# A change to a kernel

A Trainium2 kernel in raw Bass. Each change is traced through the code before it is run; then its result is given, and at the end why.

## The inputs

From the reference program:

~~~python
D_MODEL = 1024
BATCH = 1
SEQ = 256
DEPTH = 2
CHUNK = 64
Q_BLOCK = 128
ROPE_THETA = 10000.0
EPS = 1e-6
A_HEADS = 4
A_HEAD_DIM = 64
A_V_DIM = 2 * A_HEAD_DIM
B_HEADS = 8
B_KV_HEADS = 2
B_HEAD_DIM = 64
WINDOW = 128
WINDOW_CHUNKS = WINDOW // CHUNK
A_Q = A_HEADS * 2 * A_HEAD_DIM
A_K = A_HEADS * 2 * A_HEAD_DIM
A_V = A_HEADS * A_V_DIM
B_Q = B_HEADS * B_HEAD_DIM
B_K = B_KV_HEADS * B_HEAD_DIM
B_V = B_KV_HEADS * B_HEAD_DIM
L0_IN = A_Q + A_K + A_V + B_Q + B_K + B_V
L0_OUT = A_V + B_Q
L0_SPLIT = (A_Q, A_Q + A_K, A_Q + A_K + A_V, A_Q + A_K + A_V + B_Q,
            A_Q + A_K + A_V + B_Q + B_K)
C_HEADS = 16
C_Q_RANK = 256
C_KV_RANK = 128
C_NOPE = 64
C_ROPE = 32
C_V = 64
C_QK = C_NOPE + C_ROPE
C_IN = C_Q_RANK + C_KV_RANK + C_ROPE
C_OUT = C_HEADS * C_V
D_FF = 2816
N_EXPERTS = 8
TOP_K = 2
D_FF_EXPERT = 3584
kernel_name = "hybrid_diff_swa_mla_moe_trunk"
_drawn_inputs = setup_inputs
def setup_inputs(seed: int = 0) -> dict:
    key = jax.random.key(seed)
    ks = jax.random.split(key, 32)
    def w(k, shape, fan_in):
        return jax.random.normal(k, shape, jnp.float32) * fan_in ** -0.5
    def gain(k, n):
        return 1.0 + 0.05 * jax.random.normal(k, (n,), jnp.float32)
    return {
        "x": jax.random.normal(ks[0], (BATCH, SEQ, D_MODEL), jnp.float32),
        "l0_norm_attn": gain(ks[1], D_MODEL),
        "l0_w_in": w(ks[2], (D_MODEL, L0_IN), D_MODEL),
        "l0_a_q_norm": gain(ks[3], A_HEAD_DIM),
        "l0_a_k_norm": gain(ks[4], A_HEAD_DIM),
        "l0_a_lambda": 0.1 * jax.random.normal(ks[5], (4, A_HEAD_DIM), jnp.float32),
        "l0_a_subln": gain(ks[6], A_V_DIM),
        "l0_b_q_norm": gain(ks[7], B_HEAD_DIM),
        "l0_b_k_norm": gain(ks[8], B_HEAD_DIM),
        "l0_b_sinks": 0.5 * jax.random.normal(ks[9], (B_HEADS,), jnp.float32),
        "l0_w_out": w(ks[10], (L0_OUT, D_MODEL), L0_OUT),
        "l0_norm_ffn": gain(ks[11], D_MODEL),
        "l0_ffn_w_gu": w(ks[12], (D_MODEL, 2 * D_FF), D_MODEL),
        "l0_ffn_w_down": w(ks[13], (D_FF, D_MODEL), D_FF),
        "l1_norm_attn": gain(ks[14], D_MODEL),
        "l1_c_w_in": w(ks[15], (D_MODEL, C_IN), D_MODEL),
        "l1_c_q_lora_norm": gain(ks[16], C_Q_RANK),
        "l1_c_kv_lora_norm": gain(ks[17], C_KV_RANK),
        "l1_c_w_uq": w(ks[18], (C_Q_RANK, C_HEADS * C_QK), C_Q_RANK),
        "l1_c_w_ukv": w(ks[19], (C_KV_RANK, C_HEADS * (C_NOPE + C_V)), C_KV_RANK),
        "l1_c_q_norm": gain(ks[20], C_QK),
        "l1_c_k_norm": gain(ks[21], C_QK),
        "l1_c_w_out": w(ks[22], (C_OUT, D_MODEL), C_OUT),
        "l1_norm_ffn": gain(ks[23], D_MODEL),
        "l1_router": w(ks[24], (D_MODEL, N_EXPERTS), D_MODEL),
        "l1_exp_w_gu": w(ks[25], (N_EXPERTS, D_MODEL, 2 * D_FF_EXPERT), D_MODEL),
        "l1_exp_w_down": w(ks[26], (N_EXPERTS, D_FF_EXPERT, D_MODEL), D_FF_EXPERT),
    }
def setup_inputs(seed=0):
    import zlib
    import numpy as np
    out = dict(_drawn_inputs(seed))
    spreads = {}
    factors = {'l0_b_q_norm': 4.691,
     'l0_b_k_norm': 4.711,
     'l0_b_sinks': 8.0,
     'l1_c_q_lora_norm': 3.955,
     'l1_c_kv_lora_norm': 3.08,
     'l1_c_q_norm': 8.0,
     'l1_c_k_norm': 4.146}
    for name, (base, spread) in spreads.items():
        noise = np.random.default_rng([zlib.crc32(name.encode()), seed]).standard_normal(out[name].shape)
        drawn = base * np.exp(spread * noise) if base else spread * noise
        out[name] = __import__('jax').numpy.asarray(drawn.astype(out[name].dtype))
    for name, factor in factors.items():
        out[name] = (out[name] * factor).astype(out[name].dtype)
    return out
~~~

## The kernel

This version passes the check below. Parts that the changes do not touch are left out, as marked.

~~~python
import math
import numpy as np
import concourse.bass as bass
from concourse import mybir
from contextlib import ExitStack
P = 128
D = 1024
SEQ = 256
NT = SEQ // P
KC = D // P
CHUNK = 64
EPS = 1e-6
# ... lines 13 to 26 left out
COLS = 512
# ... lines 28 to 30 left out
def dense_pieces(name, rows, cols, order=None):
    out = []
    for n in order or range(-(-cols // COLS)):
        w = min(COLS, cols - n * COLS)
# ... lines 35 to 42 left out
IN0 = [("w_in0", IN0_ORDER[0], c0, c1, COLS) for c0, c1 in ((0, 1), (1, 2), (2, 4), (4, 6), (6, 8))] + IN0[2:]
# ... lines 44 to 47 left out
OUT1 = dense_pieces("w_out1", D, D)
def ffn_pieces():
    out, chunks = [], [(k, min(COLS, FF - k * COLS)) for k in range(-(-FF // COLS))]
    def down(k, w):
        return [("ffn_d", k, j, min(j + 2, w // P), w) for j in range(0, w // P, 2)]
    for k, w in chunks:
        step = PIECE // w
        for kind in ("ffn_g", "ffn_u"):
            out += [(kind, k, c, c + step, w) for c in range(0, KC, step)]
        if k:
            out += down(k - 1, COLS)
    return out + down(*chunks[-1])
FFN = ffn_pieces()
FFN_CHUNKS = -(-FF // COLS)
def transposes_act(k, c1):
    return k + 1 < FFN_CHUNKS and c1 == (2 if k + 2 == FFN_CHUNKS else 4)
GROUP = 32
SETS = 3
CHUNKS_DN = 4
def expert_order():
    order = [("gu", k, c) for k in range(2) for c in range(KC)]
    order += [("d", 0, m) for m in range(CHUNKS_DN)]
    order += [("gu", 2, c) for c in range(KC)]
    order += [("d", 1, m) for m in range(CHUNKS_DN)]
    order += [("gu", 3, c) for c in range(KC // 2)]
    order += [("d", 2, m) for m in range(CHUNKS_DN)]
    return order + [("d", 3, m) for m in range(CHUNKS_DN // 2)]
EXP = expert_order()
NU = len(EXP)
HOMES = 15
LOOP_HOMES = 14
NG = 3
CAP = NG * GROUP
GROUPS_AT = (3, 2, 3, 3, 2, 3, 3, 2)
RANK_AT = (4, 0, 1, 5, 2, 3, 6)
PASSES = 3
assert len(UQ) == SLOTS and NU % LOOP_HOMES == 0
assert min(GROUPS_AT[0], NG) * GROUP + (PASSES - 1) * CAP >= SEQ
assert SEQ * 2 // 5 <= 64 + (PASSES - 1) * CAP
TRANSFERS = [1] * NU
SLOT0 = [GROUP * sum(GROUPS_AT[:i]) for i in range(NE + 1)]
RUNS = ((0, 1), (1, 2), (2, 4), (4, 5), (5, 7), (7, 8))
BLOCK0 = (0, 128, 256, 384, 512, 608, SLOT0[NE])
SCATTER_AT = {2: 0, 3: 1, 5: 2, 6: 3, 7: 4}
MARKS = NT * len(RUNS)
GATHER_AT = {0: (1, 2), 1: (2, 4), 3: (4, 6), 5: (6, 8)}
GATHERS = {0: (0, 1)} | {i0: (i0, i1) for i0, i1 in GATHER_AT.values()}
def block_of(slot):
    b = max(b for b in range(len(BLOCK0) - 1) if BLOCK0[b] <= slot)
    return b, slot - BLOCK0[b]
def gather_banks(i0, i1):
    if i0 == 0:
        return 4, 5
    return (0, 1) if SLOT0[i1] - SLOT0[i0] <= 128 else (0, 1, 2, 7)
def gathered_through(i):
    return sum(len(gather_banks(*ij)) for i0, ij in GATHERS.items() if i0 <= i)
def gather_of(i):
    return max(i0 for i0 in GATHERS if i0 <= i)
def groups_before(p, i):
    if p == 0:
        return sum(GROUPS_AT[:i])
    return sum(GROUPS_AT) + NG * (NE * (p - 1) + i)
GU_BANKS = ((0, 1, 2), (6, 0, 1), (0, 1, 2), (0, 1, 2))
def bank_user(k, g, ng):
    uses = [(kk, gg) for kk in range(k) for gg in range(ng) if GU_BANKS[kk][gg] == GU_BANKS[k][g]]
    return uses[-1] if uses else None
def scatters_before(p, i):
    if p == 0:
        return 4 * sum(at < i for at in SCATTER_AT) + (4 if i > NE else 0)
    return 4 * len(SCATTER_AT) + 4 + 4 * (NE + 1) * (p - 1) + 4 * i
def main_transfers(i, n):
    last = i * NU + n
    return sum(TRANSFERS[k % NU] for k in range(last % HOMES, last + 1, HOMES))
def loop_transfers(n):
# ... lines 122 to 128 stand in the diff
SLAB = 16512
HI_AHEAD = (3, 4, 6)
LO_AHEAD = (5, 6)
U0 = len(STREAM)
HOME_OF = [14] + [(U0 - RING + i) % RING for i in range(RING)]
for _i in range(SLOTS):
    HOME_OF += [RING + (U0 - SLOTS + _i) % SLOTS, RING + SLOTS + (U0 - SLOTS + _i) % SLOTS]
HOME_OF += [12, 13]
assert len(HOME_OF) == HOMES and len(set(HOME_OF)) == HOMES
def first(pieces):
    return STREAM.index(pieces[0])
def piece_floats(piece):
    return PIECE if piece[0].startswith("ffn_d") else (piece[3] - piece[2]) * piece[4]
X_NORM0, X_MERGE0, X_NORM1 = 0, 4, 8
X_FFN = 12
X_NORM2 = X_FFN + NT * FFN_CHUNKS
X_LORA = X_NORM2 + 4
X_MERGE1 = X_LORA + 2
X_NORM3 = X_MERGE1 + 4
X_ACT = NT * FFN_CHUNKS
MAIN_LANDED = [sum(TRANSFERS[k % NU] for k in range(h, NE * NU, HOMES)) for h in range(HOMES)]
F_OUT0, F_UP, F_FFN, F_IN1, F_UKV, F_UQ, F_OUT1 = 1, 2, 3, 6, 7, 8, 9
GAIN_AT = {"w_in0": 0, "ffn_g": KC, "ffn_u": KC, "w_in1": 2 * KC, "w_uq": 4 * KC, "w_ukv": 4 * KC + 2}
G_MOE, N_GAINS = 3 * KC, 4 * KC + 3
def piece_halves(u):
    name, _, c0, c1, w = STREAM[u]
    n = piece_floats(STREAM[u])
    if name not in GAIN_AT:
        return ((0, n // 2, None),), ((n // 2, n, None),)
    g = GAIN_AT[name] + c0
    if c1 - c0 == 1:
        m = n // 2 if n == PIECE else n
        return tuple(((o, o + m, g),) for o in range(0, n, m))
    mid = (c1 - c0) // 2
    return tuple(tuple(((c - c0) * w, (c - c0 + 1) * w, g + c - c0) for c in part)
                 for part in (range(c0, c0 + mid), range(c0 + mid, c1)))
def half_of(u, o):
    return 2 * u + 2 if len(piece_halves(u)) == 1 or o >= piece_halves(u)[1][0][0] else 2 * u + 1
R_NORM0, R_QK0, R_SUB, R_NORM1, R_NORM2, R_LORA, R_KQ1, R_NORM3 = 0, 2, 10, 12, 14, 16, 18, 22
R_COLS = [1, 1] + [n for n in IN0_HEADS for _ in range(NT)] + [4, 4, 1, 1, 1, 1, 2, 2, 16, 16, 16, 16, 1, 1]
R_OFF = [sum(R_COLS[:i]) for i in range(len(R_COLS))]
def build(nc, A):
    f32, f32r, i32 = mybir.dt.float32, mybir.dt.float32r, mybir.dt.int32
    ALU, ACT, AX = mybir.AluOpType, mybir.ActivationFunctionType, mybir.AxisListType
    ctx = ExitStack()
    with ctx:
        def sb(name, shape, dt=f32):
            return ctx.enter_context(nc.sbuf_tensor(name, shape, dt))
        def sem(name):
            return ctx.enter_context(nc.semaphore(name))
        sb("slab", [P, 15 * PIECE])
        def placed(name, shape, dt, k):
            return nc.alloc_sbuf_tensor_at(name, shape, dt, offset=SLAB + int(k * 4 * PIECE))
        ring = placed("ring", [P, RING, PIECE], f32, 0)
        w_hi = placed("w_hi", [P, SLOTS, PIECE], f32r, RING)
        w_lo = placed("w_lo", [P, SLOTS, PIECE], f32r, RING + SLOTS)
        homes = placed("homes", [P, 15, PIECE], f32, 0)
        x = sb("x_res", [P, NT, D])
        h = sb("h_tok", [P, NT, D])
        hT_hi = placed("hT_hi", [P, KC, SEQ], f32r, 12)
        hT_lo = placed("hT_lo", [P, KC, SEQ], f32r, 13)
        aT_hi = placed("aT_hi", [P, 4, SEQ], f32r, 14)
        aT_lo = placed("aT_lo", [P, 4, SEQ], f32r, 14.5)
        ident = sb("ident", [P, P])
        stat = sb("stat", [P, sum(R_COLS)])
        neg_half = sb("neg_half", [P, 26])
        subln = sb("subln", [P, A_VD])
        sinks = sb("sinks", [P, 2, B_HEADS])
        small = sb("small", [P, 2, 32])
        q_scale = sb("q_scale", [P, 2, NT, 16])
        k_rope = sb("k_rope", [P, NT, 68])
        rinv = sb("rinv", [P, NT, 16])
        lam = sb("lam", [P, 8])
        rw = sb("rw", [P, KC, NE])
# ... lines 203 to 229 left out
        qkT0 = arena2[:, 0:13 * SEQ].rearrange("p (s n) -> p s n", s=13)
        qT1 = arena2[:, 0:16 * SEQ].rearrange("p (s n) -> p s n", s=16)
        kT1 = arena2[:, 16 * SEQ:32 * SEQ].rearrange("p (s n) -> p s n", s=16)
        z1 = arena2[:, 16 * SEQ:16 * SEQ + NT * C_IN].rearrange("p (t n) -> p t n", t=NT)
        x_cols = arena2[:, 4864:4864 + KC * SEQ].rearrange("p (c n) -> p c n", c=KC)
        logits_T = arena2[:, 6912:6912 + SEQ]
        idle = arena2[:, 0:COLS]
# ... lines 237 to 262 left out
        PS = ctx.enter_context(nc.psum_tensor("PS", [P, 8, COLS], f32))
        def bank(b):
            return PS[:, b, :]
# ... lines 266 to 280 left out
        dve_step = sem("dve_step")
# ... lines 282 to 300 left out
        scored = sem("scored")
# ... lines 302 to 355 left out
        def _(sp):
# ... lines 357 to 400 left out
            def store(p):
                for q in range(4):
                    t, c = q % 2, slice(q // 2 * COLS, (q // 2 + 1) * COLS)
# ... lines 404 to 407 left out
            most = sp.value_load(nmax_i[0:1, 0:1], min_val=0, max_val=SEQ)
# ... lines 409 to 503 left out
        def _(a):
# ... lines 505 to 539 left out
            def attention(s0, kind, ahead, i0):
                def exps(i):
# ... lines 542 to 544 left out
                    if i >= 2:
                        a.wait_ge(probs_transposed, s0 + 2 * i - 2)
                        if kind == "C":
                            a.wait_ge(probs_summed, i - 1)
                    sm = small[:, i % 2, :]
                    if kind == "AB" and j >= 2:
                        a.activation(sm[:, 16:20], sm[:, 12:16], ACT.Exp)
                    for s in range(2):
                        for m in range(2):
                            o, c = 2 * m + s, 4 * j + 2 * s + m
                            ins = a.activation(probs[:, i % 2, s, m, 0:nk],
                                               bank(6 * (i % 2) + m)[:, s * SEQ:s * SEQ + nk], ACT.Exp,
                                               bias=sm[:, 4 + o:5 + o], scale=q_scale[:, 0, t, c:c + 1],
                                               accum_out=sm[:, 8 + o:9 + o] if kind == "AB" else None)
                        ins.then_inc(exp_done, 1)
                def copy_probs(j):
                    t, p = j // 8, j % 8
                    nb = (t + 1) * (1 if kind == "AB" and p < 4 else 2)
# ... lines 563 to 568 left out
                    if kind == "AB" and p == 5:
# ... lines 570 to 605 left out
            for i, (_, n, c0, c1, w) in enumerate(IN0):
                def task():
                    q = IN0_ORDER.index(n)
                    for t in range(NT):
                        if q == 0:
                            a.wait_ge(rstd_ready, R_NORM0 + t + 1)
                        dst, src = z[:, t, n * COLS:n * COLS + w], bank((4 + 2 * q + t) % 8)[:, 0:w]
                        if n * COLS == ZB_Q:
# ... lines 614 to 616 left out
                    if q < 4:
                        a.wait_ge(evacuated, 2 * q + 2)
                        for t in range(NT):
# ... lines 620 to 622 left out
                            a.activation(sq[:, t * COLS:t * COLS + m], z[:, t, n * COLS:n * COLS + m], ACT.Square)\
# ... lines 624 to 640 left out
            attention(0, "AB", range(len(IN0) - LATE, len(IN0)), X_MERGE0)
# ... lines 642 to 653 left out
            for i, (name, k, c0, c1, w) in enumerate(FFN):
# ... lines 655 to 667 left out
                def acts():
                    if name == "ffn_u":
                        split_act(0, w)
                    else:
                        split_act(k + 1, min(COLS, FF - (k + 1) * COLS))
# ... lines 673 to 722 left out
            def query_copies(t):
# ... lines 724 to 729 left out
                for n in range(3):
                    a.activation(q1[t][:, n * COLS:(n + 1) * COLS], bank(4 * t + n), ACT.Copy,
# ... lines 732 to 761 left out
            attention(16, "C", [first(UQ) + i for i in range(len(UQ))], X_MERGE1)
# ... lines 763 to 850 left out
            most = a.value_load(nmax_i[0:1, 0:1], min_val=0, max_val=SEQ)
# ... lines 852 to 859 left out
        def _(v):
# ... lines 861 to 914 left out
            def attention(s0, kind, ahead, i0):
                def front(i):
# ... lines 917 to 924 left out
                    if kind == "AB" and j >= 2:
# ... lines 926 to 940 left out
                def back(i):
# ... lines 942 to 946 left out
                    if kind == "C":
# ... lines 948 to 966 left out
                    if kind == "AB" and j == 3:
                        v.wait_ge(squared, 11 + t)
                        mean_square(R_SUB + t, 1.0 / A_VD)
                def final(t, g):
                    v.wait_ge(pv_done, s0 + 8 * t + 4 * g + 4)
                    if kind == "AB" and g:
# ... lines 973 to 975 left out
                    elif kind == "AB":
# ... lines 977 to 989 left out
                for j in range(8):
# ... lines 991 to 999 left out
                    if j % 4 == (2 if kind == "C" else 3):
# ... lines 1001 to 1006 left out
            def add_residual(t, n, b):
                xs = x[:, t, n * COLS:(n + 1) * COLS]
# ... lines 1009 to 1020 left out
            v.memset(idle, 0.0).then_inc(idle_set, 1)
# ... lines 1022 to 1045 left out
            def chunk_heads(t, q):
                n = IN0_ORDER[q]
                return z[:, t, n * COLS:n * COLS + IN0_HEADS[q] * HD]
            for i, (_, n, c0, c1, w) in enumerate(IN0):
                def task():
# ... lines 1051 to 1056 left out
                    for t in range(NT):
                        r = R_QK0 + 2 * q + t
                        v.wait_ge(squared, 3 + 2 * q + t)
                        link(v.tensor_reduce(stat[:, R_OFF[r]:R_OFF[r] + nh],
                                             sq[:, t * COLS:t * COLS + nh * HD].rearrange("p (s n) -> p s n", n=HD),
# ... lines 1062 to 1090 left out
            attention(0, "AB", range(len(IN0) - LATE, len(IN0)), X_MERGE0)
# ... lines 1092 to 1110 left out
            for i, (name, k, c0, c1, w) in enumerate(FFN):
# ... lines 1112 to 1129 left out
                def acts():
                    split_act(k + 1, min(COLS, FF - (k + 1) * COLS))
# ... lines 1132 to 1232 left out
            attention(16, "C", [first(UQ) + i for i in range(len(UQ))], X_MERGE1)
# ... lines 1234 to 1244 left out
            v.tensor_copy(logits_T, bank(4)[:, 0:SEQ]).then_inc(logits_out, 1)
# ... lines 1246 to 1277 left out
            def add_scattered(n, b, e=None):
                v.wait_ge(scattered, per(n + 1, e, 4))
                xs = x[:, n % 2, n % 4 // 2 * COLS:(n % 4 // 2 + 1) * COLS]
# ... lines 1281 to 1357 left out
            def expert(p, i, e, ng):
# ... lines 1359 to 1363 left out
                def turned(k):
                    if p or i or k:
                        v.wait_ge(aT_ready, per(4 * gb + ng * k, e, 4 * NG))
                for k in range(SETS):
                    turned(k)
                    for g in range(ng + 2):
                        if g < ng:
                            v.wait_ge(gate_ready, per(hb + ng * k + g + 1, e, 4 * NG))
                            silu_first(k, g)
                        if 0 < g <= ng:
                            v.wait_ge(half_silu, per(hb + ng * k + g, e, 4 * NG))
                            silu_second(k, g - 1)
                        if g > 1:
                            turn(k, g - 2, 256)
                    if k == 0 and (p or i in SCATTER_AT):
                        for q in range(4):
                            add_scattered(scatters_before(p, i) + q, ADD_BANKS[q], e)
                for g in range(ng):
                    v.wait_ge(odd_copied, per(gb + g + 1, e, NG))
                    v.tensor_tensor(gate[0:64, g, :], gate[0:64, g, :], PS[0:64, GU_BANKS[SETS][g], :], ALU.add)\
                        .then_inc(set3_added, 1)
                turned(SETS)
                for g in range(ng + 2):
                    if g < ng:
                        v.wait_ge(gate_ready, per(hb + ng * SETS + g + 1, e, 4 * NG))
                        v.scalar_tensor_tensor(out=aux[GROUP:64, g, :], in0=aux[0:GROUP, g, :], scalar=1.0,
                                               in1=gate[0:GROUP, g, :], op0=ALU.add, op1=ALU.mult)\
                            .then_inc(half_silu, 1)
                    if 0 < g <= ng:
                        v.wait_ge(half_silu, per(hb + ng * SETS + g, e, 4 * NG))
                        for j in range(4):
                            c = slice(P * j, P * (j + 1))
                            ins = v.scalar_tensor_tensor(out=act_exp[GROUP * j:GROUP * (j + 1), g - 1, 0:P],
                                                         in0=aux[GROUP:64, g - 1, c], scalar=0.5,
                                                         in1=gate[GROUP:64, g - 1, c], op0=ALU.mult, op1=ALU.mult)
                        ins.then_inc(act_ready, 1)
                    if g > 1:
                        turn(SETS, g - 2, P)
                for n in range(2):
                    for g in range(ng):
                        if n == 0:
                            v.wait_ge(y_odd, per(gb + g + 1, e, NG))
                        b, o = (0, GROUP * g) if p else block_of(SLOT0[i] + GROUP * g)
                        r = slice(GROUP * n, GROUP * (n + 1))
                        v.tensor_tensor(y_blocks[b % 2][o:o + GROUP, n * COLS:(n + 1) * COLS], aux[r, g, :],
                                        PS[r, 3 + g, :], ALU.add).then_inc(y_ready, 1)
            def add_last(p):
                for q in range(4):
                    add_scattered(scatters_before(p + 1, 0) - 4 + q, LAST_BANKS[q])
            for i in range(NE):
                expert(0, i, None, GROUPS_AT[i])
            add_last(0)
            most = v.value_load(nmax_i[0:1, 0:1], min_val=0, max_val=SEQ)
            with v.If(most > 0):
                for p in range(1, PASSES):
                    v.wait_ge(stored, 64 * p)
                    v.memset(y_exp, 0.0).then_inc(y_ready, 1)
                    if p == 1:
                        v.tensor_tensor(sorted_te, sorted_te, bc(caps, 1, NT), ALU.subtract).then_inc(router_step, 1)
                    else:
                        v.tensor_scalar(sorted_slot, sorted_slot, -float(CAP), None, ALU.add).then_inc(router_step, 1)
                    v.wait_ge(router_step, p + 1)
                    mark_slots_loop(p)
                    with v.Fori(0, NE - 1) as e:
                        expert(p, 0, e, NG)
                    expert(p, 0, NE - 1, NG)
                    add_last(p)
        @block.tensor
        def _(pe):
            def product(out, xh, xl, wh, wl, start, stop):
                pe.matmul(out, xh, wh, start=start, stop=False)
                pe.matmul(out, xh, wl, start=False, stop=False)
                return pe.matmul(out, xl, wh, start=False, stop=stop)
            def keep_clock(b, n):
# ... lines 1438 to 1446 stand in the diff
                    ins = pe.transpose(bank(b)[:, c * P:(c + 1) * P], src[:, t, cc * P:(cc + 1) * P], ident[:, :])
                ins.then_inc(transposed, 1)
            def piece_wait(u, o):
                pe.wait_ge(lo_ready, half_of(u, o))
            def project(pieces, bank_of, ready):
                u0 = first(pieces)
                for i, (_, n, c0, c1, w) in enumerate(pieces):
                    for t in range(NT):
                        ready(i, n, c0, t)
                        ins = piece_products(u0 + i, t, bank_of(n, t)[:, 0:w])
                    ins.then_inc(used, 1)
            def piece_products(u, t, out):
                return chunk_products(u, t, out, STREAM[u][2], STREAM[u][3])
            def chunk_products(u, t, out, k0, k1):
                c0, w = STREAM[u][2], STREAM[u][4]
                s = u % SLOTS
                for c in range(k0, k1):
                    o = (c - c0) * w
                    piece_wait(u, o)
                    ins = product(out, hT_hi[:, c, t * P:(t + 1) * P], hT_lo[:, c, t * P:(t + 1) * P],
                                  w_hi[:, s, o:o + w], w_lo[:, s, o:o + w], c == 0, c == KC - 1)
                return ins
            def attention(s0, kind, pieces, i0, between=None):
                m0, u0 = s0 // 4, first(pieces)
                def scores(i):
                    t = i // 4
                    nk = P * (t + 1)
                    if i >= 2:
                        pe.wait_ge(exp_done, s0 + 2 * i - 2)
                    for s in range(2):
                        p = 2 * (i % 4) + s
                        for m in range(2):
                            if kind == "AB":
                                r = slice(m * HD, (m + 1) * HD)
                                q = qkT0[r, p if p < 4 else 8 + p - 4, t * P:(t + 1) * P]
                                kk = qkT0[r, 4 + p if p < 4 else 12, 0:nk]
                            else:
                                q = qT1[0:C_QK, 2 * p + m, t * P:(t + 1) * P]
                                kk = kT1[0:C_QK, 2 * p + m, 0:nk]
                            ins = pe.matmul(bank(6 * (i % 2) + m)[:, s * SEQ:s * SEQ + nk], q, kk, start=True, stop=True)
                    ins.then_inc(scored, 1)
                def transposes(i):
                    t, p = i // 8, i % 8
                    maps = 1 if kind == "AB" and p < 4 else 2
                    if maps == 1:
                        pe.wait_ge(probs_ready, 4 * t + p + 1)
                    else:
                        pe.wait_ge(exp_done, s0 + i + 1)
                    if i >= 2:
                        pe.wait_ge(probsT_ready, s0 + i - 1)
                    for m in range(maps):
                        for b in range(t + 1):
                            j = m * (t + 1) + b
                            ins = pe.transpose(bank(2 + i % 2)[:, j * P:(j + 1) * P],
                                               probs[:, i // 2 % 2, i % 2, m, b * P:(b + 1) * P], ident[:, :])
                    ins.then_inc(probs_transposed, 1)
                def values(i):
                    t, p = i // 8, i % 8
                    pe.wait_ge(probsT_ready, s0 + i + 1)
                    if i == 8:
                        pe.wait_ge(merged, m0 + 1)
                    if i == 12:
                        pe.wait_ge(lo_split, i0 + 1)
                    maps = 1 if kind == "AB" and p < 4 else 2
                    for m in range(maps):
                        if kind == "AB" and p < 4:
                            out = bank(4)[:, p * P:(p + 1) * P]
                            col, w = ZA_V + p * A_VD, A_VD
                        elif kind == "AB":
                            hd = p - 4 + 4 * m
                            out = bank(5)[:, hd * HD:(hd + 1) * HD]
                            col, w = ZB_V + m * HD, HD
                        else:
                            hd = 2 * p + m
                            out = bank(4 + hd // 8)[:, (hd % 8) * C_V:(hd % 8 + 1) * C_V]
                            col, w = hd * C_V, C_V
                        for b in range(t + 1):
                            vv = (z if kind == "AB" else v1)[:, b, col:col + w]
                            ins = pe.matmul(out, probsT[:, i % 2, m * (t + 1) + b, :], vv,
                                            start=b == 0, stop=b == t)
                    ins.then_inc(pv_done, 1)
                scores(0)
                if between is not None:
                    between()
                scores(1)
# ... lines 1532 to 1539 stand in the diff
                    transposes(2 * i + 1)
                    if i == 5:
                        pe.wait_ge(exp_done, s0 + 14)
                        transpose_half(h, 0, 1, 1)
                    if i == 7:
                        chunk_products(u0, 0, bank(0), 0, 1)
                    values(2 * i)
                    values(2 * i + 1)
                    if i == 4:
                        pe.wait_ge(merged, m0 + 2)
                        transpose_half(h, 0, 0, 5)
                chunk_products(u0, 0, bank(0), 1, 2)
                for g in range(2):
                    pe.wait_ge(merged, m0 + 3 + g)
                    transpose_half(h, 1, g, 4 + g)
                chunk_products(u0, 0, bank(0), 2, 4)
                pe.wait_ge(lo_split, i0 + 2)
                chunk_products(u0 + 1, 0, bank(0), 4, 8).then_inc(early_out, 1)
            pe.wait_ge(idle_set, 1)
            idle_clock(7, 3)
            pe.wait_ge(ident_loaded, 16)
            for g in range(2):
                for t in range(NT):
# ... lines 1563 to 1568 stand in the diff
                k = 2 * IN0_ORDER.index(n) + t
                if k < NT:
                    pe.wait_ge(lo_split, X_NORM0 + t + 1 + (2 if c0 >= KC // 2 else 0))
                if k >= 8 and c0 == 0:
                    pe.wait_ge(evacuated, k - 7)
            project(IN0, bank0, ready0)
            pe.wait_ge(evacuated, 10)
            for t in range(NT):
                pe.wait_ge(qk_normed, 3 + t)
                for g in range(4):
                    for j in range(4 * g, min(4 * g + 4, 13)):
                        if j < 8:
                            src = z[:, t, j * P:(j + 1) * P]
                        else:
                            src = z[:, t, ZB_Q + (j - 8) * P:ZB_Q + (j - 7) * P]
                        ins = pe.transpose(bank(4 * t + g)[:, (j % 4) * P:(j % 4 + 1) * P], src, ident[:, :])
                    ins.then_inc(qk_transposed, 1)
            pe.wait_ge(qkT_ready, 4)
            pe.wait_ge(qkT_copied, 4)
            attention(0, "AB", OUT0, X_MERGE0)
            def first_halves(updated, banks):
                for t in range(NT):
                    pe.wait_ge(x_updated, updated + t)
                    transpose_half(x, t, 0, banks[t])
            def rest_of_out(pieces, i0, updated, banks):
                u0 = first(pieces)
                for i in range(2):
                    pe.wait_ge(lo_split, i0 + 3 + i)
                    piece_products(u0 + i, 1, bank(6)).then_inc(used, 1)
                piece_products(u0 + 2, 0, bank(1))
                piece_products(u0 + 2, 1, bank(7)).then_inc(used, 1)
                first_halves(updated, banks)
                piece_products(u0 + 3, 0, bank(1)).then_inc(first_tile, 1)
                piece_products(u0 + 3, 1, bank(7)).then_inc(used, 1)
            rest_of_out(OUT0, X_MERGE0, 1, (2, 3))
            f0 = first(FFN)
            def second_half1(t):
                pe.wait_ge(x_updated, 3 + t)
                pe.wait_ge(lo_split, X_NORM1 + t + 1)
                transpose_half(x, t, 1, 2 + t)
            def transpose_act(k, t, w):
                pe.wait_ge(act_ready, 2 * k + t + 1)
                for j in range(w // P):
                    ins = pe.transpose(bank(2 + t)[:, j * P:(j + 1) * P], act[:, t, j * P:(j + 1) * P], ident[:, :])
                ins.then_inc(transposed, 1)
            for i, (name, k, c0, c1, w) in enumerate(FFN):
                u = f0 + i
                s = u % SLOTS
                for t in range(NT):
                    if i == 0:
                        second_half1(t)
                        pe.wait_ge(lo_split, X_NORM1 + t + 1)
                    elif i == 1:
                        pe.wait_ge(lo_split, X_NORM1 + NT + t + 1)
                    if name in ("ffn_g", "ffn_u"):
                        if name == "ffn_g" and c0 == 0 and k == 1 and t == 1:
                            transpose_act(0, 1, COLS)
                        if name == "ffn_g" and c0 == 0 and k >= 1:
                            pe.wait_ge(act_ready, 2 * k + t - 1)
                        if name == "ffn_u" and c0 == 0 and k >= 1:
                            pe.wait_ge(lo_split, X_FFN + 2 * k + t - 1)
                        out = bank(t if name == "ffn_g" else 2 + t)[:, 0:w]
                        for c in range(c0, c1):
                            o = (c - c0) * w
                            piece_wait(u, o)
                            ins = product(out, hT_hi[:, c, t * P:(t + 1) * P], hT_lo[:, c, t * P:(t + 1) * P],
                                          w_hi[:, s, o:o + w], w_lo[:, s, o:o + w], c == 0, c == KC - 1)
                    else:
                        if c0 == 0:
                            pe.wait_ge(lo_split, X_FFN + 2 * k + t + 1)
                        last = k == FFN_CHUNKS - 1
                        for n in range(2):
                            if last and t == 1 and n == 1:
                                for g in range(2):
                                    pe.wait_ge(x_updated, 5 + g)
                                    transpose_half(x, 0, g, g)
                            for j in range(c0, c1):
                                o = (j - c0) * D + n * COLS
                                piece_wait(u, o)
                                ins = product(bank(4 + 2 * t + n), aT_hi[:, j, t * P:(t + 1) * P],
                                              aT_lo[:, j, t * P:(t + 1) * P], w_hi[:, s, o:o + COLS],
                                              w_lo[:, s, o:o + COLS], k == 0 and j == 0,
                                              last and j == w // P - 1)
                            if last and t + n < 2:
                                ins.then_inc(first_tile, 1)
                    if name == "ffn_u" and c1 == KC and k == 0 and t == 0:
                        ins.then_inc(first_tile, 1)
                ins.then_inc(used, 1)
                if name == "ffn_u" and c1 == KC and k == 0:
                    transpose_act(0, 0, w)
                if name == "ffn_d" and transposes_act(k, c1):
                    for t in range(NT):
                        transpose_act(k + 1, t, min(COLS, FF - (k + 1) * COLS))
            u = first(IN1)
            pe.wait_ge(lo_split, X_NORM2 + 1)
            piece_products(u, 0, bank(4)[:, 0:C_IN])
            for g in range(2):
                pe.wait_ge(x_updated, 7 + g)
                transpose_half(x, 1, g, 2 + g)
            pe.wait_ge(lo_split, X_NORM2 + 2)
            piece_products(u + 1, 0, bank(4)[:, 0:C_IN]).then_inc(first_tile, 1)
            pe.wait_ge(lo_split, X_NORM2 + 3)
            piece_products(u, 1, bank(5)[:, 0:C_IN]).then_inc(used, 1)
            def transpose_lora(t):
                pe.wait_ge(evacuated, 11 + t)
                for c in range(3):
                    ins = pe.transpose(bank(6 + t)[:, c * P:(c + 1) * P], z1[:, t, c * P:(c + 1) * P], ident[:, :])
                ins.then_inc(transposed, 1)
            transpose_lora(0)
            pe.wait_ge(lo_split, X_NORM2 + 4)
            piece_products(u + 1, 1, bank(5)[:, 0:C_IN]).then_inc(used, 1)
            u = first(UKV)
            for t in range(NT):
                if t:
                    pe.wait_ge(lo_split, X_LORA + NT)
                else:
                    pe.wait_ge(lo_split, X_LORA + 1)
                for n in range(4):
                    if t == 0 and n == 2:
                        transpose_lora(1)
                    o = n * COLS
                    piece_wait(u, o)
                    ins = product(bank(4 * t + n), hT_hi[:, 2, t * P:(t + 1) * P], hT_lo[:, 2, t * P:(t + 1) * P],
                                  w_hi[:, u % SLOTS, o:o + COLS], w_lo[:, u % SLOTS, o:o + COLS], True, True)
                ins.then_inc((first_tile, used)[t], 1)
            for t in range(NT):
                pe.wait_ge((v_copied, v_ready)[t], 1)
                for n in range(len(UQ)):
                    u = first(UQ) + n
                    for c in range(C_QR // P):
                        o = c * COLS
                        piece_wait(u, o)
                        ins = product(bank(4 * t + n), hT_hi[:, c, t * P:(t + 1) * P], hT_lo[:, c, t * P:(t + 1) * P],
                                      w_hi[:, u % SLOTS, o:o + COLS], w_lo[:, u % SLOTS, o:o + COLS],
                                      c == 0, c == C_QR // P - 1)
                    if t:
                        ins.then_inc(used, 1)
                    elif n == len(UQ) - 1:
                        ins.then_inc(first_tile, 1)
            def transpose_heads1(src, bank0):
                for g in range(4):
                    for j in range(4):
                        hd = 4 * g + j
                        ins = pe.transpose(bank(bank0 + g)[0:C_QK, j * P:(j + 1) * P],
                                           src[:, hd * C_QK:(hd + 1) * C_QK], ident[:, :])
                    ins.then_inc(qk_transposed, 1)
            for t in range(NT):
                pe.wait_ge(qk_normed, 5 + t)
                pe.wait_ge(q_evac, 3 * t + 3)
                transpose_heads1(k1[:, t, :], 4 * t)
            pe.wait_ge(qk_normed, 7)
            pe.wait_ge(qkT_ready, 7)
            pe.wait_ge(qkT_copied, 5)
# ... lines 1722 to 1727 stand in the diff
                transpose_heads1(q1[1], 2)
            attention(16, "C", OUT1, X_MERGE1, last_heads)
            rest_of_out(OUT1, X_MERGE1, 9, (0, 2))
            for t in range(NT):
                pe.wait_ge(x_updated, 11 + t)
                transpose_half(x, t, 1, 2 * t + 1)
            pe.wait_ge(x_copied, 2)
            pe.wait_ge(x_copied_odd, 2)
            for j in range(2):
                for q in range(4):
                    c = 2 * q + j
                    ins = pe.matmul(PS[GROUP * q:GROUP * (q + 1), 4, 0:SEQ], rw_gained[:, c, :], x_cols[:, c, :],
                                    start=j == 0, stop=j == 1)
            ins.then_inc(routed, 1)
            pe.wait_ge(logits_out, 1)
            pe.wait_ge(moe_loaded, 64)
            for t in range(NT):
                ins = pe.matmul(bank(5)[:, t * NE:(t + 1) * NE], logits_T[:, t * P:(t + 1) * P], fold,
                                start=True, stop=True)
            ins.then_inc(folded, 1)
            def token_clock(n):
                for _ in range(n):
                    pe.matmul(bank(3)[:, 0:SEQ], x_cols[:, 0, 0:P], x_cols[:, 0, :], start=True, stop=True)
            token_clock(6)
            pe.wait_ge(ranks_ready, 1)
            sel = rt[:, 192:208]
            pe.matmul(bank(6)[:, 0:8], triu, sel[:, 0:8], start=True, stop=True)
            pe.matmul(bank(6)[:, 8:16], ones, sel[:, 0:8], start=True, stop=False)
            pe.matmul(bank(6)[:, 8:16], triu, sel[:, 8:16], start=False, stop=True).then_inc(counted, 1)
            pe.matmul(bank(7)[:, 0:8], ones, sel[:, 0:8], start=True, stop=False)
            pe.matmul(bank(7)[:, 0:8], ones, sel[:, 8:16], start=False, stop=True).then_inc(counted, 1)
            def gather(i0):
                pe.wait_ge(h_ready, NT)
                i0, i1 = GATHERS[i0]
                n, banks = SLOT0[i1] - SLOT0[i0], gather_banks(i0, i1)
                per_bank = KC // len(banks)
                for q, b in enumerate(banks):
                    for c in range(per_bank):
                        for t in range(NT):
                            cc = per_bank * q + c
                            ins = pe.matmul(bank(b)[:, c * n:(c + 1) * n], h[:, t, cc * P:(cc + 1) * P],
                                            packed[:, t, SLOT0[i0]:SLOT0[i1]], start=t == 0, stop=t == NT - 1)
                    ins.then_inc(gathered, 1)
            def gather_loop(i):
                for b in range(2):
                    for c in range(4):
                        for t in range(NT):
                            cc = 4 * b + c
                            if isinstance(i, int):
                                oh = onehot[:, t, i, :]
                            else:
                                oh = onehot[:, t, bass.ds(i, 1), :].rearrange("p e n -> p (e n)")
                            ins = pe.matmul(bank(b)[:, c * CAP:(c + 1) * CAP], h[:, t, cc * P:(cc + 1) * P], oh,
                                            start=t == 0, stop=t == NT - 1)
                    ins.then_inc(gathered, 1)
            def scatter(weights, y, n, banks, halves=(0, 1)):
                for half in halves:
                    for t in range(NT):
                        pe.matmul(bank(banks[2 * half + t]), weights[0:n, t * P:(t + 1) * P],
                                  y[0:n, half * COLS:(half + 1) * COLS], start=True, stop=True).then_inc(scattered, 1)
            def scatter_block(b, banks, halves=(0, 1)):
                scatter(scatT_blocks[:, b, :], y_blocks[b % 2], BLOCK0[b + 1] - BLOCK0[b], banks, halves)
            def transpose_scatters():
                pe.wait_ge(onehot_ready, 2 * MARKS)
                for b in range(6):
                    s0, s1 = BLOCK0[b], BLOCK0[b + 1]
                    for t in range(NT):
                        o = 256 * (b % 2) + P * t
                        ins = pe.transpose(bank(3 + b // 2)[0:s1 - s0, o:o + P], packed_gated[:, t, s0:s1], ident[:, :])
                    if b % 2:
                        ins.then_inc(scat_transposed, 1)
            def transpose_scatters_loop(p):
                pe.wait_ge(onehot_ready, 2 * MARKS + 4 * p)
                for b in range(4):
# ... lines 1802 to 1809 left out
            def expert(p, i, e, ng, last):
# ... lines 1811 to 1818 left out
                for n, (kind, k, c) in enumerate(EXP):
                    if kind == "gu" and k == 0:
# ... lines 1821 to 1826 left out
                    if kind == "d" and c == 0:
# ... lines 1828 to 1841 left out
                    for g in range(ng):
                        if kind == "gu":
# ... lines 1844 to 1854 left out
                            for q in range(4):
                                cc = c if k < SETS else 2 * c + q // 2
                                ins = pe.matmul(PS[GROUP * q:GROUP * (q + 1), GU_BANKS[k][g], :],
                                                xT[:, cc, o + g * GROUP:o + (g + 1) * GROUP], w[:, q * COLS:(q + 1) * COLS],
# ... lines 1859 to 1861 left out
                        else:
# ... lines 1863 to 1865 left out
                            for q in range(4):
                                ins = pe.matmul(PS[GROUP * q:GROUP * (q + 1), 3 + g, :], tokens_T(k, c, q // 2, g),
                                                w[:, q * COLS:(q + 1) * COLS], start=k == 0 and c == 0, stop=end)
# ... lines 1869 to 1871 left out
                    if kind == "gu" and k == 0 and c == KC - 1:
# ... lines 1873 to 1882 left out
                    if kind == "d" and k == SETS - 1 and c == CHUNKS_DN - 2:
# ... lines 1884 to 1899 left out
            most = pe.value_load(nmax_i[0:1, 0:1], min_val=0, max_val=SEQ)
# ... lines 1901 to 1918 left out
def dense_tiles(inputs):
# ... lines 1920 to 1922 left out
    for u, piece in enumerate(STREAM):
        name, n, c0, c1, w = piece
        rows, n0 = columns(inputs[src[name]]), n * COLS
# ... lines 1926 to 1932 left out
def shape_tables():
    def rope(dim):
        inv = (np.float32(10000.0) ** (-np.arange(0, dim, 2, dtype=np.float32) / np.float32(dim))).astype(np.float32)
        ang = np.arange(SEQ, dtype=np.float32)[:, None] * inv[None, :]
# ... lines 1937 to 1947 left out
def expert_tiles(gu, down):
    tiles = np.empty((NE, NU, P, PIECE), np.float32)
    halves = gu.reshape(NE, KC, P, 2, FFE)
    for n, (kind, k, c) in enumerate(EXP):
        if kind == "d":
# ... lines 1953 to 1955 left out
            else:
                rows = down[:, r:r + COLS].reshape(NE, 4, 4, GROUP, D).transpose(0, 2, 1, 3, 4)
# ... lines 1958 to 1961 left out
        else:
            both = halves[:, 2 * c:2 * c + 2, :, :, k * 1024:k * 1024 + COLS]
            tiles[:, n] = both.transpose(0, 2, 1, 3, 4).reshape(NE, P, PIECE)
    return tiles
def kernel(**inputs):
# ... lines 1967 to 1977 left out
    for name, arr in data.items():
        arrays[f"in_{name}"] = arr
        A[name] = nc.dram_tensor(f"in_{name}", arr.shape, mybir.dt.from_np(arr.dtype), kind="ExternalInput").ap()
    A["out"] = nc.dram_tensor("out_0", data["x"].shape, mybir.dt.float32, kind="ExternalOutput").ap()
# ... lines 1982 to 1984 left out
~~~

## The check

Each version is built for the chip and then run in the instruction-level simulator with its race detector on. The run must end, and the outputs must be finite and agree with the reference within bounds. A version can fail by a data race, a semaphore race, a deadlock, NaN or inf, wrong values, a read of memory that it has not written, or a refusal by the build. The simulator fills memory that was never written with NaN and refuses most reads of bytes that still belong to an earlier tile.

## Change 1, to the kernel above

~~~diff
--- before.py
+++ after.py
@@ -122,7 +122,7 @@
     every = sum(TRANSFERS[n % LOOP_HOMES::LOOP_HOMES])
     return every, sum(TRANSFERS[n % LOOP_HOMES:n + 1:LOOP_HOMES])
 STREAM = IN0 + OUT0 + FFN + IN1 + UKV + UQ + OUT1
-FILL = (3, 3, 3, 3, 1)
+FILL = {"AB": (9, 3, 3, 3, 7), "C": (3, 3, 3, 3, 1)}
 SCAT_BANKS = (3, 4, 5, 7)
 ADD_BANKS = (3, 4, 5, 7)
 LAST_BANKS = (0, 1, 2, 6)
@@ -1438,9 +1438,9 @@
                 for _ in range(n):
                     pe.matmul(bank(b), hT_hi[:, 0, 0:P], hT_hi[:, 0:2, :].rearrange("p c n -> p (c n)"),
                               start=True, stop=True)
-            def idle_clock(b, n):
+            def idle_clock(b, n, w=COLS):
                 for _ in range(n):
-                    pe.matmul(bank(b), idle[:, 0:P], idle, start=True, stop=True)
+                    pe.matmul(bank(b)[:, 0:w], idle[:, 0:P], idle[:, 0:w], start=True, stop=True)
             def transpose_half(src, t, g, b):
                 for c in range(4):
                     cc = 4 * g + c
@@ -1532,8 +1532,8 @@
                 if between is not None:
                     pe.wait_ge(qkT_ready, 17)
                 for i in range(8):
-                    if i < len(FILL):
-                        keep_clock(2, FILL[i])
+                    if i < len(FILL[kind]):
+                        keep_clock(2, FILL[kind][i])
                     if i + 2 < 8:
                         scores(i + 2)
                     transposes(2 * i)
@@ -1563,6 +1563,7 @@
                     if g == 0:
                         pe.wait_ge(x_loaded[t], 16)
                     transpose_half(x, t, g, 2 * t + g)
+            idle_clock(7, 3, SEQ)
             def bank0(n, t):
                 return bank((4 + 2 * IN0_ORDER.index(n) + t) % 8)
             def ready0(i, n, c0, t):
@@ -1722,6 +1723,7 @@
             transpose_heads1(q1[0], 0)
             pe.wait_ge(qkT_ready, 12)
             def last_heads():
+                keep_clock(0, 12)
                 pe.wait_ge(qk_normed, 8)
                 pe.wait_ge(qkT_ready, 13)
                 pe.wait_ge(qkT_copied, 7)
~~~

### Trace

1. Hunks in order.
   - `FILL` becomes a dict: "AB" is (9, 3, 3, 3, 7), "C" keeps (3, 3, 3, 3, 1).
   - `idle_clock` gains a width `w=COLS`, and slices its PSUM output and moving operand by it.
   - The attention loop indexes `FILL[kind]`, with `keep_clock` still on bank 2.
   - `idle_clock(7, 3, SEQ)` is added after the four x transposes; it touches bank 7 and `idle`.
   - `keep_clock(0, 12)` becomes the first statement of `last_heads`; it touches bank 0 and reads `hT_hi[:, 0:2, :]`.

2. Does `FILL[kind]` resolve? The two calls pass "AB" and "C", and both are keys. Both tuples have length 5, so `i < len(FILL[kind])` admits i = 0..4 as before.

3. Can more fills in bank 2 hit a reader? At i = 1 the bank's last content is transposes(0). `values(0)` waited `probsT_ready >= s0 + 1`, and `values(1)` waited s0 + 2, so the copy out of bank 2 is finished. At i = 4 the content is transposes(6), and `values(6)` waited s0 + 7. At i = 0 the PE has passed `pe.wait_ge(qkT_ready, 4)` and `pe.wait_ge(qkT_copied, 4)`. After each fill, `transposes(2 * i)` writes bank 2 itself with no reader between. Only the repeat count differs, 9 for 3 and 7 for 1.

4. Could the longer AB fills read `hT_hi` while it is rewritten? The first new h columns come from `transpose_half(h, 0, 0, 5)` at the end of trip i = 4, and from `transpose_half(h, 0, 1, 1)` in trip 5. The last fill is at the head of trip 4, earlier in PE order. The Trainium skill's TensorE page states that matmuls start and complete in program order, so a splitter waiting for those transposes follows the fills.

5. Narrow idle products: `bank(7)[:, 0:256]` receives `idle[:, 0:P]` against `idle[:, 0:256]`, a 128x256 fp32 output of 1 KiB, inside one bank. The default w = 512 leaves the first call unchanged. `idle` was written by `v.memset(idle, 0.0)` and the PE waited `idle_set`.

6. Does bank 7 belong to anyone there? The x transposes use banks 2t + g = 0..3. `bank0` reaches bank 7 at order 1, t = 1, a later PE write with start at c == 0. Evacuation of that bank follows it. As for `idle`, the printed overlay qkT0 is filled only after `qk_transposed`, later in PE order. Other parts of the arena layout are left out, so nothing more is claimed.

7. Now `last_heads`. `attention(16, "C", OUT1, X_MERGE1, last_heads)` runs `scores(0)`, then `between()`, then `scores(1)`. With i = 0, `bank(6 * (i % 2) + m)` gives banks 0 and 1; t = 0, nk = 128. Bank 0 receives columns 0..127 (s = 0) and 256..383 (s = 1). The last product, in bank 1, does `then_inc(scored, 1)`.

8. The next PE instructions are now twelve `pe.matmul(bank(0), ..., start=True, stop=True)`, each covering all 512 columns and 128 partitions. Are the scores in bank 0 consumed by then? ScalarE's `exps(0)` reads `bank(6 * (i % 2) + m)[:, s * SEQ:s * SEQ + nk]`, that is bank 0 for m = 0, and signals `exp_done` afterwards.

9. Does any wait stand between? `keep_clock` has none; `pe.wait_ge(qk_normed, 8)`, `qkT_ready` 13 and `qkT_copied` 7 come after it, and they concern q1[1] and heads rather than the exponentials. The legitimate reuse of bank 0, `scores(2)`, guards itself with `pe.wait_ge(exp_done, s0 + 2 * i - 2)`, i.e. 18, and comes later. No wait therefore makes the twelve writes follow the ScalarE reads.

10. Might the old contents be dead? `transpose_heads1(q1[1], 2)` writes banks 2..5 and `scores(1)` writes 6 and 7. No later product restores bank 0 before `exps(0)`; those scores are live. The clobber would also give wrong probabilities for m = 0 of the first group. The skill's PSUM page additionally describes a TensorE write beside a ScalarE read of one bank and quadrant as `PSUM_COLLISION`.

11. Weighing: the dict, the wider AB fills and the narrow idle call close on printed lines, save the unseen arena layout. No wait holds the bank 0 fill back until its reader is done, on any schedule. Wrong values would follow from the same overwrite, but the race detector should meet the unordered access first. No added wait exists, so a hang is not expected. The forecast is a data race on PSUM bank 0 in the "C" attention.

Verdict before the run: it fails with a data race (chance of passing: 3 in 100).

### Result

The version failed with a data race.

~~~text
PsumBankConflict: PSUM bank conflict (core 0): DVE WRITE(PS) and the earlier PE WRITE(PS) both use PSUM bank 0, partitions 0-31, and nothing orders them: the earlier instruction is PE instruction #1623 and engine DVE is only synchronized with PE instructions through #1611.
Prior Instruction I-12376 :  PE Matmult out=[dt.float32@PS_set:[[4096, 128], [1, 512]]] in=[dt.float32r@hT_hi_53_set:[[2048, 128], [1, 512]], dt.float32r@hT_hi_53_set:[[2048, 128], [1, 128]]] start_tensor_calc=True stop_tensor_calc=True tile_size=(128, 128) tile_position=(0, 0) 
Current Instruction I-8335 : DVE Memset wait:S[scored]>=9 out=[dt.float32@PS_set+64:[[4096, 64], [256, 4], [1, 64]]] mode=Const constant=4048155338  update:S[dve_step]++1
~~~

## Trying a fix

Steps 7 to 9 found it: PE #1611 is the product behind `scored` 9, #1623 the twelfth fill, and the DVE memset waits only for 9. A repair needs a free bank: bank 2 after `qkT_ready` 13 and `qkT_copied` 7, before the `qk_normed` wait, without delaying `scores(0)`.

~~~diff
--- before.py
+++ after.py
@@ -1724,8 +1724,8 @@
             pe.wait_ge(qkT_ready, 12)
             def last_heads():
-                keep_clock(0, 12)
-                pe.wait_ge(qk_normed, 8)
                 pe.wait_ge(qkT_ready, 13)
                 pe.wait_ge(qkT_copied, 7)
+                keep_clock(2, 12)
+                pe.wait_ge(qk_normed, 8)
                 transpose_heads1(q1[1], 2)
             attention(16, "C", OUT1, X_MERGE1, last_heads)
~~~

Past the AB counts of 4 and 4, the waits cover 9 + 3 = 12 copies, matching the twelve head groups transposed so far, so bank 2 should have no reader left. `transpose_heads1(q1[1], 2)` then overwrites it in PE order. Banks 0 and 1 keep their scores. The same three waits remain, so no deadlock is expected. The left-out copies and a fault hidden later are the remaining risk. Chance of passing: 91 in 100.

The patched version passed the check.

The pass confirms in the simulator that bank 2 is free after `qkT_ready` 13 and `qkT_copied` 7; that each left-out copy adds one to those counts was inferred. The patched version was not run on a chip. It cures the fault: the fills leave the live scores and no wait is added. They no longer overlap the waits for 13 and 7, only the one for `qk_normed` 8. The kept hunks were not tested alone.

## Why change 1 failed

The rule is in the message: two engines on one bank and the same 32-partition quadrant need an order between them. The Trainium skill's PSUM page agrees. Before the change, PE next wrote bank 0 in `scores(2)`, behind its `exp_done` wait, and the increment of `scored` covered the earlier writes. A chip would be harmed too: a collision error is possible, and the fills overwrite scores still to be read (not run).

The trace in hindsight. Steps 7 to 9 decided it. Step 8 named ScalarE's `exps(0)` as the other party; the checker met a DVE Memset first, whose lines are left out, so that pair could only be approached from the `scored` increment. The same fills, which no wait holds back, are the cause in both. The wrong probabilities of step 10 were not observed in a run. The pass of the patched version, which keeps the dict, the longer AB fills and the narrow `idle_clock`, bears out steps 3 to 6 in the simulator; the arena layout of step 6 stays unseen, but the run met no conflict there.

To carry over. When a dummy matmul that keeps the PE clock up is added between a signalled product and its consumers, check that its PSUM bank holds no result still to be read or masked, and that every other engine's access to that bank and quadrant is ordered with it. The semaphore raised before it does not cover it.
